# A change to a kernel

A Trainium2 kernel in raw Bass. Each change is traced through the code before it is run; then its result is given, and at the end why.

## The inputs

From the reference program:

~~~python
D_MODEL = 1024
BATCH = 1
SEQ = 256
DEPTH = 2
GRID_W = 64
CTX_LEN = 256
N_MIXERS = 4
D_FF = -(-8 * D_MODEL // (3 * 256)) * 256
DEEPNORM_ALPHA = (2 * DEPTH) ** 0.25
DEEPNORM_BETA = (8 * DEPTH) ** -0.25
LN_EPS = 1e-5
RMS_EPS = 1e-6
ROPE_BASE = 10000.0
CHUNK = 64
NEG_INF = -1e30
RET_HEADS = 4
RET_DK = D_MODEL // RET_HEADS
RET_DV = 2 * RET_DK
NA_HEADS = 16
NA_DH = D_MODEL // NA_HEADS
NA_WIN_ROWS = 8
NA_WIN_COLS = 16
NA_QBLOCK_W = 16
NA_BAND_W = NA_QBLOCK_W + NA_WIN_COLS
MLA_HEADS = 16
MLA_NOPE = 64
MLA_ROPE = 32
MLA_V = 64
MLA_Q_LORA = 512
MLA_KV_LORA = 256
MLA_QBLOCK = 128
HG_EXPAND = 128
HG_HEADS = D_MODEL // HG_EXPAND
HG_DI = D_MODEL // HG_HEADS
HG_FDIM = HG_HEADS * HG_EXPAND
DN_HEADS = 8
DN_HEAD_DIM = 128
DN_WIDTH = DN_HEADS * DN_HEAD_DIM
DN_CONV = 4
DN_CHUNK = 64
DA_HEADS = 12
DA_HEAD_DIM = 64
DA_WIDTH = DA_HEADS * DA_HEAD_DIM
DA_PATTERNS = ((128, 1), (512, 4), (2048, 16))
DA_BLOCK = 128
ALIBI_MAX_EXP = 8.0
D_FF_2 = 2816
N_ADA = 9
def setup_inputs(seed=0):
    out = dict(first_inputs(seed))
    for name, value in second_inputs(seed + 1).items():
        if name != "x":
            out[name + "_2"] = value
    return out
def setup_inputs(seed=0):
    import zlib
    import numpy as np
    out = dict(_drawn_inputs(seed))
    spreads = {}
    factors = {'ada_b': 5.332,
     'ln_g': 2.697,
     'na_rpb': 8.0,
     'ln_ffn1_2': 8.0,
     'ln_mix_2': 8.0,
     'ln_ffn2_2': 8.0,
     'a_log_2': 2.702,
     'dn_norm_2': 8.0,
     'final_norm_2': 2.832}
    for name, (base, spread) in spreads.items():
        noise = np.random.default_rng([zlib.crc32(name.encode()), seed]).standard_normal(out[name].shape)
        drawn = base * np.exp(spread * noise) if base else spread * noise
        out[name] = __import__('jax').numpy.asarray(drawn.astype(out[name].dtype))
    for name, factor in factors.items():
        out[name] = (out[name] * factor).astype(out[name].dtype)
    return out
~~~

## The kernel

This version passes the check below. Parts that the changes do not touch are left out, as marked.

~~~python
from contextlib import ExitStack, contextmanager
import numpy as np
import concourse.bass as bass
from concourse import mybir
F32 = mybir.dt.float32
F32R = mybir.dt.float32r
ALU = mybir.AluOpType
ACT = mybir.ActivationFunctionType
AX = mybir.AxisListType
P = 128
T = 256
D = 1024
KD = D // P
# ... lines 14 to 17 left out
RMS_EPS = 1e-6
RING = 4
SIDE1 = 768
# ... lines 21 to 23 left out
NA_H, NA_COLS, GRID = 16, 31, 64
DN_H = 8
DA_H, DA_DH = 12, 64
DA_W = DA_H * DA_DH
HALF = P // 2
NLEV = 7
TRI = 3 * P
IN_Z, IN_BA = 3 * D, 4 * D
# ... lines 32 to 36 left out
    ident = np.eye(P)
    ones = np.ones((P, P))
# ... lines 39 to 41 left out
    rows, cols = (t // GRID).astype(np.float32), (t % GRID).astype(np.float32)
# ... lines 43 to 62 left out
        row, col = (p % HALF)[:, None] >> j, np.arange(HALF)[None, :] >> j
        low = (row // 2 == col // 2) & (row % 2 == 1) & (col % 2 == 0)
# ... lines 65 to 69 left out
class Program:
    def __init__(self, nc, counted):
# ... lines 72 to 76 left out
        self.last = {}
        self.loops = []
        self.n_loops = 0
        self.eng = {"pe": nc.tensor, "dve": nc.vector, "act": nc.scalar, "pool": nc.gpsimd, "sp": nc.sync}
        for engine in ("pe", "dve", "act", "pool"):
            self.sem("done_" + engine, engine)
            self.last[engine] = ("done_" + engine,)
            self.sem("settled_" + engine)
        self.sem("settled_sp")
    def sem(self, name, owner=None):
        self.sems[name] = self.nc.alloc_semaphore(name)
        self.base[name] = 0
        self.owner[name] = owner
        return name
# ... lines 91 to 97 left out
    def now(self, engine):
        return [self.at(name) for name in self.last[engine]]
    def wait(self, engine, *values):
        for v in values:
            if v is not None and not (isinstance(v[1], int) and v[1] <= 0):
                self.eng[engine].wait_ge(self.sems[v[0]], v[1])
    def up(self, ins, name, n=1):
        ins.then_inc(self.sems[name], n)
        self.base[name] += n
        if self.owner[name]:
            self.last[self.owner[name]] = (name,)
        return self.at(name)
    def settle(self, engine):
        self.eng[engine].sem_inc(self.sems["settled_" + engine], 1)
# ... lines 112 to 116 left out
    def fence(self):
        now = {e: self.now(e) for e in self.last}
        for e in now:
            self.wait(e, *[v for o in now for v in now[o]])
# ... lines 121 to 124 left out
        before = dict(self.base)
# ... lines 126 to 140 left out
def build(nc, a, out, slopes, upto=99):
    p = Program(nc, slopes)
    V, S, G, TE, SY = nc.vector, nc.scalar, nc.gpsimd, nc.tensor, nc.sync
    fixed = ExitStack()
    def sb(stack, name, shape, dt=F32):
        return stack.enter_context(nc.sbuf_tensor(name, shape, dt))
# ... lines 147 to 153 left out
    sq = sb(fixed, "squares", [P, KD, T])
    table0 = sb(fixed, "ident_ones", [P, 2 * P])
    ident, ones = table0[:, 0:P], table0[:, P:2 * P]
    par = sb(fixed, "vectors", [P, 6, P])
    cact = sb(fixed, "silu_c", [P, 3 * KD])
    mods1 = sb(fixed, "modulation_1", [P, 2, 6 * KD, 2])
    mods2 = sb(fixed, "modulation_2", [P, 2, 9 * KD])
    cur = sb(fixed, "modulation_now", [P, 9 * KD])
# ... lines 162 to 166 left out
    banks = [nc.alloc_psum_tensor(f"bank{i}", [P, 512], F32) for i in range(8)]
    GB = [[banks[0], banks[1]], [banks[2], banks[3]]]
    AB = banks[4:8]
    arrived = [p.sem(f"weights_arrived{i}") for i in range(RING)]
    slot_read = [p.sem(f"slot_read{i}", "dve") for i in range(RING)]
    used = [p.sem(f"weights_used{i}", "pe") for i in range(2)]
    evac = [p.sem(f"evacuated{i}", "dve") for i in range(2)]
    vecs = p.sem("vectors_arrived")
    st = {"slot": 0, "pair": 0, "set": 0, "staged": [], "side": []}
    def load(parts):
# ... lines 177 to 182 stand in the diff
            tot = sum(x.shape[2] for x in parts)
            dst = raw[s][:, 0:kc * tot].rearrange("p (k c) -> p k c", k=kc)[:, :, off:off + c]
            p.up(SY.dma_start(dst, ap), arrived[s], 16)
            off += c
        return s, parts[0].shape[1] * off
    def stage(parts):
        s, n = load(parts)
        b = st["pair"]
        st["pair"] = 1 - b
        hi, lo, src = w_hi[b][:, 0:n], w_lo[b][:, 0:n], raw[s][:, 0:n]
        t = act(hi, src, ACT.Copy, after=[p.at(arrived[s]), p.at(used[b])])
        dve(V.tensor_tensor, lo, src, hi.bitcast(F32), ALU.subtract, after=[t], also=slot_read[s])
        st["staged"].append((s, b, parts[0].shape[1]))
    def slab(compute, evacuate, keep_set=False):
# ... lines 197 to 200 left out
        p.wait("pe", p.at(slot_read[s]), p.at(evac[i]))
        w = [x[b][:, :].rearrange("p (k c) -> p k c", k=kc) if kc * (SLOT // kc) == SLOT
             else x[b][:, 0:kc * (SLOT // kc)].rearrange("p (k c) -> p k c", k=kc) for x in (w_hi, w_lo)]
        last = compute(w, GB[i], b)
# ... lines 205 to 209 left out
    def wview(b, kc, c):
        return [x[b][:, 0:kc * c].rearrange("p (k c) -> p k c", k=kc) for x in (w_hi, w_lo)]
    def passes(out_, l, r, first, last):
        TE.matmul(out_, l[0], r[0], start=first, stop=False)
        TE.matmul(out_, l[0], r[1], start=False, stop=False)
        return TE.matmul(out_, l[1], r[0], start=False, stop=last)
    def feature_major(out_, w, c0, act_, toks, kc=KD, k0=0, first=True, last=True):
        for k in range(kc):
            m = passes(out_, [x[:, k, c0:c0 + P] for x in w], [x[:, k0 + k, toks] for x in act_],
                       first and k == 0, last and k == kc - 1)
        return m
    def token_major(out_, w, c0, c1, act_, tok0, kc=KD):
# ... lines 222 to 225 left out
    def stream(n, parts, one, m=RING, side=None):
# ... lines 227 to 243 left out
    def wv(ap):
        return ap.rearrange("(k p) n -> p k n", p=P)
    def cols(v, c0, n):
        return v[:, :, bass.ds(c0, n)]
# ... lines 248 to 275 left out
    x_in = p.sem("tokens_arrived")
    for g, srcs in enumerate(groups):
        r0 = 0
        for s_ in srcs:
            vector_load(rows[r0:r0 + s_.shape[0], g, :], s_)
            r0 += s_.shape[0]
    for half, src in enumerate((a["x"], a["ctx"])):
        p.up(SY.dma_start(tok[:, half, :, :], src[0].rearrange("(a p) n -> p a n", p=P)), x_in, 16)
    p.wait("pe", p.at(vecs))
    for g, srcs in enumerate(groups):
        r0 = sum(s_.shape[0] for s_ in srcs)
        t = p.do("pe", TE.transpose, AB[g % 4][:, 0:r0], rows[0:r0, g, :], ident[0:r0, 0:r0],
                 after=[*p.now("dve")] if g >= 4 else [])
        dve(V.tensor_copy, par[:, g, 0:r0], AB[g % 4][:, 0:r0], after=[t])
        if g == 0:
            act(cact[:, :], par[:, 0, 0:3 * KD], ACT.Silu, after=[*p.now("dve")])
    for e in ("dve", "act"):
# ... lines 293 to 299 stand in the diff
                st["set"] = 1 - i
                ws = raw[s][:, :].rearrange("p (k c) -> p k c", k=KD)
                p.wait("pe", p.at(arrived[s]), p.at(slot_read[(s - 2) % RING]))
                for k in range(KD):
                    m = TE.matmul(GB[i][0][0:2, 0:T], cact[:, k:k + KD + 1:KD], ws[:, k, :], start=k == 0,
                                  stop=k == KD - 1)
# ... lines 306 to 320 stand in the diff
    def side_steps(wk, c0, width, vec_cols):
        def step(k):
            i = k % 2
            buf = side_w[i][:, 0:width]
            p.wait("sp", p.at(side_read[i]))
            p.up(SY.dma_start(buf, wk[:, k, bass.ds(c0, width)]), side_in[i], 16)
            p.wait("dve", p.at(side_in[i]), *p.now("dve"), *p.now("pe") if k == 0 else [])
            for n, v in enumerate(vec_cols):
                acc, c = side_acc[:, n * width:(n + 1) * width], cact[:, v + k:v + k + 1]
                also = side_read[i] if n == len(vec_cols) - 1 else None
# ... lines 331 to 335 left out
    def side_finish(width, dst, bias):
        n = width // P
        bank, raised = GB[st["set"]][0], evac[st["set"]]
# ... lines 339 to 350 left out
    def rsqrt(dst, src, scale, eps, after):
        t = dve(V.tensor_scalar, dst, src, scale, eps, ALU.mult, ALU.add, after=after)
        t = act(dst, dst, ACT.Sqrt, after=[t])
        return dve(V.reciprocal, dst, dst, after=[t])
    def bc(x, n):
        return x.unsqueeze(1).broadcast_to([P, n, x.shape[1]])
    def layer_norm(hx, gcol, bcol):
# ... lines 358 to 360 left out
        for q in range(2):
            x = hx[:, 4 * q:4 * q + 4, :]
            t = dve(V.tensor_tensor, x, x, bc(stat[0][:, 0:T], 4), ALU.subtract, after=[t])
            t2 = act(sq[:, 4 * q:4 * q + 4, :], x, ACT.Square, after=[t], settled=True)
        p.wait("pe", t2)
# ... lines 366 to 377 left out
        return dve(V.tensor_tensor, lo, tmp, hi.bitcast(F32), ALU.subtract, after=[t, th])
    def split(x, hi, lo, after, settled=False):
        th = act(hi, x, ACT.Copy, after=after, settled=settled)
        return dve(V.tensor_tensor, lo, x, hi.bitcast(F32), ALU.subtract, after=[th])
    def feed_forward(gate_up, w_down, act_, out_one, side=None):
# ... lines 383 to 390 left out
                def compute(_, bank, __):
                    for c in range(2):
                        m = feature_major(bank[0][:, c * T:(c + 1) * T], w, c * P, act_, slice(0, T))
                    return m
                def evacuate(bank, t, raised):
                    t1 = act(gate[q][:, :], bank[0][:, 0:T], ACT.Silu, after=[t])
                    t2 = dve(V.tensor_tensor, prod[q][:, :], gate[q][:, :], bank[0][:, T:2 * T], ALU.mult,
                             after=[t1], also=raised)
                    hi, lo = (x[:, bass.ds(i, 1), :].rearrange("p a t -> p (a t)") for x in mid)
                    split(prod[q][:, :], hi, lo, [t2], settled=True)
# ... lines 401 to 406 left out
            def parts(i, j):
                return [cols(wd[j % 2], i * 2 * P + (j // 2) * P, P)]
# ... lines 409 to 415 left out
                    def compute(_, bank, __):
                        return feature_major(bank[0][:, (j // 2) * T:(j // 2 + 1) * T], w, 0, mid, slice(0, T),
                                             kc=HK, k0=(j % 2) * HK, first=j % 2 == 0, last=j % 2 == 1)
                    def evacuate(bank, t, raised):
                        out_one(i * 2, bank[0][:, 0:T], t, None)
                        out_one(i * 2 + 1, bank[0][:, T:2 * T], t, raised)
# ... lines 422 to 438 left out
    def nm():
        names[0] += 1
        return f"tmp{names[0]}"
    cosT, sinT, dist, colwin = t1tab[:, 0:T], t1tab[:, T:2 * T], t1tab[:, 2 * T:4 * T], t1tab[:, 4 * T:4 * T + GRID]
    tab_t = p.up(SY.dma_start(t1tab[:, :], a["table1"]), p.sem("table1_arrived"), 16)
    pad_d = nc.dram_tensor("rpb_padded", [NA_H, 7, 2 * GRID], F32)
    exp_d = nc.dram_tensor("rpb_expanded", [GRID, NA_H * 7, GRID], F32)
    bias_sem = p.sem("bias_tables")
    t = pool(G.memset, pad[:, :], 0.0)
    p.wait("pool", t)
    for hh in range(NA_H):
# ... lines 450 to 452 left out
    t = p.up(G.dma_start(pad_d[:, :, :].rearrange("h j c -> (h j) c"), pad[:, :]), bias_sem, 16)
    p.wait("pool", t)
    with p.loop(GRID) as c:
        p.up(G.dma_start(exp_d[bass.ds(c, 1), :, :].rearrange("o r c -> (o r) c"),
                         pad_d[:, :, bass.ds(GRID - 1 - c, GRID)].rearrange("h j c -> (h j) c")), bias_sem, 16)
    bias_t = p.at(bias_sem)
    p.wait("pe", p.at(x_in))
    for half in range(2):
        for tt in range(2):
# ... lines 462 to 472 left out
    def tail(layer, half, w13, w2, side=None):
# ... lines 474 to 476 left out
        with ExitStack() as f:
# ... lines 478 to 483 left out
            def out_one(c, psum, t, raised):
                hc = hx[:, bass.ds(c, 1), :].rearrange("p a t -> p (a t)")
                g_ = small[:, 0:1]
                t0 = dve(V.tensor_copy, g_, cur[:, bass.ds(c + 5 * KD, 1)], after=[*p.now("dve")])
                t0 = dve(V.tensor_scalar, hc, hc, ALPHA, None, ALU.mult)
                dve(V.scalar_tensor_tensor, hc, psum, g_, hc, ALU.mult, ALU.add, after=[t, t0], also=raised)
            w13v = wv(w13)
            feed_forward([w13v[:, :, 0:FF], w13v[:, :, FF:2 * FF]], wv(w2), af, out_one, side)
        layer_norm(hx, gb(C_LNG, 1), gb(C_LNB, 1))
# ... lines 493 to 515 stand in the diff
        tmp = stat[1:3]
        both_modulated(0, am, [x[:, 0:T] for x in tmp])
        dve(V.memset, y[:, :, :], 0.0)
        lg = small[:, 8:16]
        t = act(lg, ret_dec[:, :], ACT.Exp, after=[p.at(vecs)])
        dve(V.tensor_scalar, lg, lg, -1.0, None, ALU.mult, after=[t])
        Pc = sb(f, "ret_probs_ctx", [P, 2, T])
        Pm = sb(f, "ret_probs", [P, 4, T])
        o = sb(f, "ret_out", [P, 4, 2 * T])
# ... lines 525 to 539 stand in the diff
                stage([cols(wi, hd * RET_DK, RET_DK)])
                for which, dst in enumerate((q, k_)):
                    nxt = [cols(wi, hd * RET_DK + D, RET_DK)] if which == 0 else \
                          [cols(wi, hd * RET_DV + 2 * D, T)]
                    stage(nxt)
                    w = wview(st["staged"][0][1], KD, T)
                    def compute(_, bank, __):
                        for c in range(2):
                            m = feature_major(bank[c][:, :], w, c * P, am, slice(0, 2 * T))
                        return m
                    def evacuate(bank, t, raised):
# ... lines 551 to 553 left out
                        A, B = tmp[0], tmp[1]
                        t1 = dve(V.tensor_tensor, A[:, 0:T], x1, cosT, ALU.mult, after=[t, tab_t, *p.now("dve"), *p.now("act")])
                        t1 = dve(V.tensor_tensor, A[:, T:2 * T], x2, sinT, ALU.mult)
                        t1 = dve(V.tensor_tensor, B[:, 0:T], x1, sinT, ALU.mult)
                        t1 = dve(V.tensor_tensor, B[:, T:2 * T], x2, cosT, ALU.mult)
# ... lines 559 to 562 left out
                for j in range(2):
# ... lines 564 to 568 left out
                    def compute(_, bank, __):
                        for tt in range(4):
                            m = token_major(bank[tt // 2][:, (tt % 2) * T:(tt % 2 + 1) * T], w, 0, T, am, tt * P)
                        return m
                    def evacuate(bank, t, raised):
                        for c in range(2):
                            dve(V.tensor_copy, v[:, 2 * c:2 * c + 2, j * T:(j + 1) * T],
                                bank[c][:, :].rearrange("p (a n) -> p a n", a=2), after=[t],
                                also=raised if c else None)
# ... lines 578 to 582 left out
                A, B = tmp[0][:, :], tmp[1][:, :]
# ... lines 584 to 623 left out
                p.wait("pe", t2)
# ... lines 625 to 627 left out
            with ExitStack() as g2:
# ... lines 629 to 631 left out
                for j in range(2):
                    stage([cols(wi, hd * RET_DV + (4 * D + T), T)] if j == 0 else [cols(wo_h, 0, T)])
                    w = wview(st["staged"][0][1], KD, T)
                    def compute(_, bank, __):
                        for c in range(2):
                            m = feature_major(bank[c][:, :], w, c * P, am, slice(0, 2 * T))
                        return m
                    def evacuate(bank, t, raised):
                        for c in range(2):
                            A = tmp[c][:, :]
# ... lines 642 to 652 left out
                    def compute(_, bank, __):
                        for c in range(2):
                            m = feature_major(bank[c][:, :], w, c * P, z, slice(0, 2 * T), kc=4)
                        return m
                    def evacuate(bank, t, raised):
                        for c in range(2):
                            yc = y[:, 2 * j + c, :]
                            dve(V.tensor_tensor, yc, yc, bank[c][:, :], ALU.add, after=[t],
                                also=raised if c else None)
# ... lines 662 to 665 left out
        for half in range(2):
# ... lines 667 to 672 left out
    def dump(src):
        with ExitStack() as f:
            rows_out = [sb(f, nm(), [P, D]) for _ in range(2)]
            for tt in range(2):
# ... lines 677 to 682 left out
                p.wait("sp", t)
                p.up(SY.dma_start(out[0, tt * P:(tt + 1) * P, :], rows_out[tt][:, :]), stored, 16)
            p.wait("sp", p.at(stored))
            p.wait("pool", p.at(bias_sem))
    stored = p.sem("stored")
# ... lines 688 to 692 left out
        st["side"] = side_steps(wv(a["ada_w_2"][layer]), block * SW, SW, (2 * KD,))
# ... lines 694 to 700 left out
    def attention(pairs, parts, project, bias_of, bias_done, scores, chunks, probs, transposed, value_pair, values, dst,
                  side=None):
        def one_pair(n, even, ahead, further):
# ... lines 704 to 706 left out
            p.wait("pe", p.at(evac[st["set"] ^ 1]), p.at(bias_done))
# ... lines 708 to 741 left out
            for e in range(2):
                p.wait("pe", *tT[2 * e:2 * e + 2], p.at(raised))
# ... lines 744 to 769 left out
    with ExitStack() as f:
# ... lines 771 to 775 left out
        k_ = sb(f, nm(), [P, 2 * T])
# ... lines 777 to 784 left out
            def compute(_, bank, __):
                for tt in range(4):
                    m = token_major(bank[tt // 2][:, (tt % 2) * T:(tt % 2 + 1) * T], w, 0, T, am, tt * P)
                return m
            def evacuate(bank, t, raised):
                for c in range(2):
                    dve(V.tensor_copy, v[:, 2 * c:2 * c + 2, bass.ds(i * T, T)],
                        bank[c][:, :].rearrange("p (a n) -> p a n", a=2), after=[t], also=raised if c else None)
            slab(compute, evacuate)
        stream(4, lambda i: [cols(wq, i * T + 2 * D, T)], values)
        u_sem = p.sem("na_bias_arrived")
        u_done = p.sem("na_bias_ready", "pool")
        p.wait("pool", bias_t)
        ex = exp_d[:, :, :].rearrange("c (g e j) k -> g c e j k", g=NA_H // 2, e=2)
        def na_bias(n, free):
            p.wait("pool", *free)
            for half in range(2):
                for e in range(2):
                    src = ex[bass.ds(n, 1), :, e, 1 - half:7 - half, :].rearrange("g c j k -> c (g j) k")
                    p.up(G.dma_start(U[half * GRID:(half + 1) * GRID, e, :, :], src), u_sem, 16)
            u = U[:, :, :, :].rearrange("p e j k -> p (e j) k")
            pool(G.tensor_tensor, out=u, in0=u, in1=bc(colwin, 12), op=ALU.add, after=[p.at(u_sem), tab_t], also=u_done)
        def na_project(n):
            w = wview(st["staged"][0][1], KD, T)
            def compute(_, bank, __):
                feature_major(bank[0][:, 0:T], w, 0, am, slice(0, T))
                return feature_major(bank[1][:, :], w, P, am, slice(0, 2 * T))
            def evacuate(bank, t, raised):
                t1 = act(k_[:, :], bank[1][:, :], ACT.Copy, after=[t])
                dve(V.tensor_scalar, q[:, :], bank[0][:, 0:T], (D // NA_H) ** -0.5, None, ALU.mult, after=[t, t1],
                    also=raised)
# ... lines 816 to 833 left out
        dve(V.tensor_scalar, hx, hx, ALPHA, None, ALU.mult, after=[*p.now("dve")])
        p.wait("dve", *p.now("dve"))
        p.wait("pe", *p.now("dve"))
        def residual(src, wvw, kc, hx, gate_cols, scale=None):
            def one(i):
                w = wview(st["staged"][0][1], kc, T)
                def compute(_, bank, __):
                    for c in range(2):
                        m = feature_major(bank[0][:, c * T:(c + 1) * T], w, c * P, src, slice(0, T), kc=kc)
                    return m
# ... lines 844 to 864 left out
    p.wait("sp", *[v for e in p.last for v in p.now(e)])
    tab2 = p.up(SY.dma_start(t2tab[:, :], a["table2"]), p.sem("table2_arrived"), 16)
# ... lines 867 to 871 left out
    da_dist, da_lnc, gt_m, le_m, incl, strict = (take(n) for n in (TRI, TRI, P, T, TRI, TRI))
# ... lines 873 to 884 left out
    cw_l = sb(b2, "conv_now", [P, 4, 3, DN_H])
# ... lines 886 to 892 left out
    def normed(hx, j, am, tmp):
        t = rms_scale(hx, stat[0][:, 0:T])
        t = dve(V.tensor_tensor, sq[:, :, :], hx, bc(stat[0][:, 0:T], KD), ALU.mult, after=[t, *p.now("pe")])
        for k in range(KD):
            sh, sc = cur[:, 3 * j * KD + k:3 * j * KD + k + 1], cur[:, (3 * j + 1) * KD + k:(3 * j + 1) * KD + k + 1]
# ... lines 898 to 901 left out
    def macaron(l, j, wg, wu, wd):
        with ExitStack() as f:
            am = [sb(f, nm(), [P, KD, T], F32R) for _ in range(2)]
            tmp = [sb(f, nm(), [P, T]) for _ in range(2)]
            normed(h, j, am, tmp)
            def out_one(c, psum, t, raised):
                hc = h[:, bass.ds(c, 1), :].rearrange("p a t -> p (a t)")
                g_ = small[:, 0:1]
                t0 = dve(V.tensor_copy, g_, cur[:, bass.ds(c + (3 * j + 2) * KD, 1)], after=[*p.now("dve")])
                dve(V.scalar_tensor_tensor, hc, psum, g_, hc, ALU.mult, ALU.add, after=[t, t0], also=raised)
# ... lines 912 to 917 stand in the diff
            u = [sb(f, nm(), [P, KD, T], F32R) for _ in range(2)]
            tmp = [sb(f, nm(), [P, T]) for _ in range(2)]
            ya = sb(f, "branch_a", [P, KD, T])
            zo = sb(f, "dn_gate_out", [P, DN_H, T])
            beta = sb(f, "beta", [P, 2, DN_H])
            gdec = sb(f, "log_decay", [P, 2, DN_H])
            rk = sb(f, "key_scale", [P, 2, 2, DN_H])
            rqb = sb(f, "query_scale_beta", [P, 2, 2, DN_H])
            normed(h, 1, u, tmp)
            wi = lv(a["w_in_2"], l)
# ... lines 928 to 930 left out
            def compute(_, bank, __):
                for tt in range(2):
                    m = token_major(bank[0][:, tt * 16:(tt + 1) * 16], wba, 0, 16, u, tt * P)
                return m
            def evacuate(bank, t, raised):
                dve(V.tensor_copy, ba[:, :, :].rearrange("p a n -> p (a n)"), bank[0][:, 0:32], after=[t], also=raised)
# ... lines 937 to 958 left out
            with ExitStack() as f2:
                vb = sb(f2, "dn_v_beta", [P, DN_H, 2, P])
                MT = sb(f2, "dn_m_t", [P, DN_H, TRI])
                Aqk = sb(f2, "dn_qk", [P, DN_H, TRI])
                with ExitStack() as f3:
                    qa = sb(f3, "dn_q", [P, DN_H, T])
                    ka = sb(f3, "dn_k", [P, DN_H, T])
# ... lines 966 to 1069 stand in the diff
                    XTc = sb(f3, "inv_tiles_t", [P, 2, DN_H, HALF])
                    Y = [sb(f3, nm(), [P, DN_H, HALF]) for _ in range(2)]
                    fl = lambda x: x.rearrange("p a t -> p (a t)")
                    rows_of = [slice(0, HALF), slice(HALF, P)]
                    blk = [slice(i * HALF, (i + 1) * HALF) for i in range(DN_H)]
                    def each_tile(bank, lhs, rhs):
                        p.settle("pe")
# ... lines 1077 to 1091 left out
                    for j in range(1, NLEV - 1):
                        ty = []
                        for tt in range(2):
# ... lines 1095 to 1097 left out
                            ty.append(dve(V.tensor_tensor, Y[tt][:, :, :], AB[2 * tt][:, :].rearrange("p (a n) -> p a n", a=DN_H),
                                          bc(lev[j], DN_H), ALU.mult, after=[t]))
                        for tt in range(2):
                            p.wait("pe", ty[tt])
                            t1 = each_tile(AB[2 * tt + 1], lambda i, r_: XTc[r_, tt, i, :], lambda i, r_: Y[tt][r_, i, :])
                            t2 = each_tile(banks[2 * tt], lambda i, r_: Y[tt][r_, i, :], lambda i, r_: XTc[r_, tt, i, :])
                            x, xt = fl(Xc[:, tt]), fl(XTc[:, tt])
# ... lines 1105 to 1111 stand in the diff
                        for i in range(DN_H):
                            m = TE.matmul(AB[2 * tt][low, blk[i]], MT[top, i, tt * T + HALF:tt * T + P], Xc[top, tt, i, :],
                                          start=True, stop=True)
                        t = p.up(m, "done_pe")
                        ty[tt] = act(fl(Y[tt])[low, :], AB[2 * tt][low, :], ACT.Copy, after=[t])
                        for r_ in rows_of:
                            dve(V.tensor_copy, XT[r_, tt, :, r_], XTc[r_, tt], after=[joined[tt]])
# ... lines 1119 to 1129 left out
                    for gi in range(2):
                        h0 = 4 * gi
# ... lines 1132 to 1155 left out
                        for i in range(2):
                            s2_ = sq[:, 2 * i:2 * i + 2, :].rearrange("p a t -> p (a t)")
                            t1 = act(s2_, AB[2 + i][:, :], ACT.Square, after=[t])
                            p.wait("pe", t1)
# ... lines 1160 to 1170 left out
                    def compute(_, bank, __):
                        for c in range(2):
                            m = feature_major(bank[0][:, c * T:(c + 1) * T], w, c * P, src, slice(0, T), kc=kc)
                        return m
                    def evacuate(bank, t, raised):
                        dve(V.tensor_copy, dst[:, 2 * i:2 * i + 2, :].rearrange("p a t -> p (a t)"), bank[0][:, :],
                            after=[t], also=raised)
# ... lines 1178 to 1198 left out
                    def compute(_, bank, __):
                        for tt in range(2):
                            m = token_major(bank[0][:, tt * T:(tt + 1) * T], w, 0, T, u, tt * P)
                        return m
                    def evacuate(bank, t, raised):
                        dve(V.tensor_copy, v[:, :, i * T:(i + 1) * T], bank[0][:, :].rearrange("p (a n) -> p a n", a=2),
                            after=[t], also=raised)
# ... lines 1206 to 1214 left out
                    def compute(_, bank, __):
                        for c in range(2):
                            m = feature_major(bank[c][:, 0:T], w, c * P, u, slice(0, T))
                        return m
                    def evacuate(bank, t, raised):
                        t1 = act(qk[:, 1, :], bank[1][:, 0:T], ACT.Copy, after=[t])
                        dve(V.tensor_scalar, qk[:, 0, :], bank[0][:, 0:T], DA_DH ** -0.5, None, ALU.mult, after=[t, t1],
                            also=raised)
# ... lines 1223 to 1246 left out
                    def compute(_, bank, __):
                        for c in range(2):
                            m = feature_major(bank[0][:, c * T:(c + 1) * T], w, c * P, u, slice(0, T))
                        return m
# ... lines 1251 to 1263 left out
                    def compute(_, bank, __):
                        for c in range(2):
                            m = feature_major(bank[0][:, c * T:(c + 1) * T], w, c * P, mg, slice(0, T))
                        return m
# ... lines 1268 to 1318 left out
    for _ in range(2):
# ... lines 1320 to 1323 left out
~~~

## The check

Each version is built for the chip and then run in the instruction-level simulator with its race detector on. The run must end, and the outputs must be finite and agree with the reference within bounds. A version can fail by a data race, a semaphore race, a deadlock, NaN or inf, wrong values, a read of memory that it has not written, or a refusal by the build. The simulator fills memory that was never written with NaN and refuses most reads of bytes that still belong to an earlier tile.

## Change 1, to the kernel above

~~~diff
--- before.py
+++ after.py
@@ -177,6 +177,8 @@
         s = st["slot"]
         st["slot"] = (s + 1) % RING
         p.wait("sp", p.at(slot_read[s]))
+        if p.loops:
+            p.settle("sp")
         off = 0
         for ap in parts:
             kc, c = ap.shape[1], ap.shape[2]
@@ -293,7 +295,7 @@
         p.wait(e, p.at(vecs))
     def ada_first(wk, dst, bias):
         with ExitStack() as f:
-            row = sb(f, "modulation_rows", [2, 6 * D])
+            row = sb(f, "modulation_rows", [2, 2 * D])
             def one(n):
                 s, _ = load([cols(wk, n * T, T)])
                 i = st["set"]
@@ -306,15 +308,15 @@
                 t = p.up(m, "done_pe")
                 dve(V.tensor_copy, row[:, bass.ds(n * T, T)], GB[i][0][0:2, 0:T], after=[t], also=slot_read[s])
             p.wait("pe", *p.now("act"))
-            with p.loop(6 * KD // 2 // RING) as i:
+            with p.loop(2 * KD // 2 // RING) as i:
                 for j in range(RING):
                     one(i * RING + j)
             p.wait("pe", *p.now("dve"))
-            for n in range(6 * KD):
+            for n in range(2 * KD):
                 m = TE.transpose(AB[0][:, 2 * n:2 * n + 2], row[:, n * P:(n + 1) * P], ident[0:2, 0:2])
             t = p.up(m, "done_pe")
-            dve(V.tensor_tensor, dst, AB[0][:, 0:12 * KD].rearrange("p (n v) -> p n v", v=2),
-                bias.unsqueeze(2).broadcast_to([P, 6 * KD, 2]), ALU.add, after=[t])
+            dve(V.tensor_tensor, dst, AB[0][:, 0:4 * KD].rearrange("p (n v) -> p n v", v=2),
+                bias.unsqueeze(2).broadcast_to([P, 2 * KD, 2]), ALU.add, after=[t])
             p.fence()
     side_in = [p.sem(f"side_arrived{i}") for i in range(2)]
     side_read = [p.sem(f"side_read{i}", "dve") for i in range(2)]
@@ -493,23 +495,23 @@
         p.fence()
     def sb_half(half):
         return hb[:, bass.ds(half, 1), :, :].rearrange("p a k t -> p (a k) t")
-    def modulation_of(layer, vec):
-        t = dve(V.tensor_copy, cur[:, 0:6 * KD], mods1[:, layer, :, bass.ds(vec, 1)].rearrange("p c v -> p (c v)"),
-                after=[*p.now("dve")])
-        for c in (1, 4):
+    def modulation_of(layer, vec, n=6):
+        t = dve(V.tensor_copy, cur[:, 0:n * KD],
+                mods1[:, layer, 0:n * KD, bass.ds(vec, 1)].rearrange("p c v -> p (c v)"), after=[*p.now("dve")])
+        for c in (1, 4)[:n // 2]:
             t = dve(V.tensor_scalar, cur[:, c * KD:(c + 1) * KD], cur[:, c * KD:(c + 1) * KD], 1.0, None, ALU.add,
                     after=[t])
         return t
     def both_modulated(layer, am, tmp):
         for half in range(2):
-            t = modulation_of(layer, half)
+            t = modulation_of(layer, half, 2)
             p.wait("act", t)
             for k in range(KD):
                 sl = slice(half * T, (half + 1) * T)
                 split_affine(hb[:, half, k, :], cur[:, KD + k:KD + k + 1], cur[:, k:k + 1],
                              am[0][:, k, sl], am[1][:, k, sl], tmp[k % 2][:, :], [t])
             p.fence()
-    ada_first(wv(a["ada_w"][0]), mods1[:, 0, :, :], par[:, 1, 0:6 * KD])
+    ada_first(wv(a["ada_w"][0]), mods1[:, 0, 0:2 * KD, :], par[:, 1, 0:2 * KD])
     with ExitStack() as f:
         am = [sb(f, nm(), [P, KD, 2 * T], F32R) for _ in range(2)]
         y = sb(f, "mixer_out", [P, KD, 2 * T])
@@ -525,15 +527,18 @@
         p.fence()
         wi = wv(a["ret_w_in"])
         with p.loop(RET_H) as hd:
-            nq = SIDE1 // P
-            for g_ in range(2):
-                s_ = side_steps(wv(a["ada_w"][1]), (hd * 2 + g_) * SIDE1, SIDE1, (0, KD))
-                st["side"] += [lambda x=x, y=y: (x(), y()) for x, y in zip(s_[::2], s_[1::2])]
-                end = lambda g_=g_: side_finish(
-                    SIDE1, [mods1[:, 1, bass.ds((hd * 2 + g_) * nq, nq), v_:v_ + 1].rearrange("p n v -> p (n v)")
-                            for v_ in range(2)], par[:, 1, bass.ds((hd * 2 + g_) * nq + 6 * KD, nq)])
-                if g_ == 0:
-                    st["side"].append(end)
+            end = None
+            for layer, width, c0 in ((1, SIDE1, 0), (1, SIDE1, 0), (0, D // 2, 2 * KD), (0, D // 2, 2 * KD)):
+                g_ = len(st["side"]) // 2 % 2
+                nq = width // P
+                chunk = (hd * 2 + g_) * nq + c0
+                steps = side_steps(wv(a["ada_w"][layer]), chunk * P, width, (0, KD))
+                if end:
+                    steps[0] = lambda end=end, x=steps[0]: (end(), x())
+                st["side"] += [lambda x=steps[i:i + 4]: [y() for y in x] for i in (0, 4)]
+                end = lambda layer=layer, width=width, chunk=chunk, nq=nq: side_finish(
+                    width, [mods1[:, layer, bass.ds(chunk, nq), v_:v_ + 1].rearrange("p n v -> p (n v)")
+                            for v_ in range(2)], par[:, 1, bass.ds(chunk + 6 * KD * layer, nq)])
             with ExitStack() as g1:
                 q, k_ = (h[:, 4 * i:4 * i + 4, :].rearrange("p (c a) t -> p c (a t)", a=2) for i in range(2))
                 v = sb(g1, nm(), [P, 4, RET_DV])
@@ -912,6 +917,9 @@
             feed_forward([lv(wg, l), lv(wu, l)], lv(wd, l), am, out_one)
             p.fence()
     KB = DA_W // P
+    conv_read = [p.sem(n, "act") for n in ("conv_qk_read", "conv_v_read")]
+    prep_a, prep_d = p.sem("head_qk_ready", "act"), p.sem("head_steps_ready", "dve")
+    head_done = [p.sem(f"head_done{b}", "dve") for b in range(2)]
     da_done = p.sem("da_bias_ready", "dve")
     def mixer(l):
         with ExitStack() as f:
@@ -966,104 +974,134 @@
                     with ExitStack() as f4:
                         cin = sb(f4, "conv_in", [P, 3, T + 3])
                         cy = sb(f4, "conv_out", [P, 3, T])
-                        vf = sb(f4, "dn_v", [P, T])
                         cw = sb(f4, "taps", [P, 4, 3])
                         dve(V.memset, cin[:, :, 0:3], 0.0)
                         p.fence()
-                        with p.loop(DN_H) as hd:
-                            stage([cols(wi, hd * P, P), cols(wi, hd * P + D, P)])
-                            stage([cols(wi, hd * P + 2 * D, P), cols(wi, hd * P + IN_Z, P)])
-                            dve(V.tensor_copy, cw[:, :, :], cw_l[:, :, :, bass.ds(hd, 1)].rearrange("p j x h -> p j (x h)"))
-                            for j in range(2):
-                                w = wview(st["staged"][0][1], KD, T)
-                                def compute(_, bank, __):
-                                    for c in range(2):
-                                        m = feature_major(bank[0][:, c * T:(c + 1) * T], w, c * P, u, slice(0, T))
-                                    return m
-                                def evacuate(bank, t, raised):
-                                    if j == 0:
-                                        dve(V.tensor_copy, cin[:, 0:2, 3:], bank[0][:, :].rearrange("p (a t) -> p a t", a=2),
-                                            after=[t], also=raised)
+                        row = lambda x, hd: x[:, bass.ds(hd, 1), 0:T].rearrange("p a t -> p (a t)")
+                        def parts(hd, j):
+                            c = (2 * D, IN_Z) if j else (0, D)
+                            return [cols(wi, hd * P + c[0], P), cols(wi, hd * P + c[1], P)]
+                        def convolve(xs, t, reader, raised=None):
+                            for jj in range(4):
+                                for x in xs:
+                                    src, tap = cin[:, x, jj:jj + T], cw[:, jj, x:x + 1]
+                                    if jj == 0:
+                                        t1 = dve(V.tensor_scalar, cy[:, x, :], src, tap, None, ALU.mult, after=[*t, reader],
+                                                 also=raised)
                                     else:
-                                        t1 = act(zo[:, bass.ds(hd, 1), :].rearrange("p a t -> p (a t)"),
-                                                 bank[0][:, T:2 * T], ACT.Silu, after=[t], settled=True)
-                                        dve(V.tensor_copy, cin[:, 2, 3:], bank[0][:, 0:T], after=[t, t1], also=raised)
-                                slab(compute, evacuate)
-                                for x in ((0, 1) if j == 0 else (2,)):
-                                    t = dve(V.tensor_scalar, cy[:, x, :], cin[:, x, 0:T], cw[:, 0, x:x + 1], None, ALU.mult,
-                                            after=[*p.now("dve")])
-                                    for jj in range(1, 4):
-                                        t = dve(V.scalar_tensor_tensor, cy[:, x, :], cin[:, x, jj:jj + T],
-                                                cw[:, jj, x:x + 1], cy[:, x, :], ALU.mult, ALU.add, after=[t])
-                            act(qa[:, bass.ds(hd, 1), :].rearrange("p a t -> p (a t)"), cy[:, 0, :], ACT.Silu, after=[t], settled=True)
-                            act(ka[:, bass.ds(hd, 1), :].rearrange("p a t -> p (a t)"), cy[:, 1, :], ACT.Silu)
-                            t = act(vf[:, :], cy[:, 2, :], ACT.Silu)
-                            p.wait("pe", t)
-                            for tt in range(2):
-                                m = TE.transpose(AB[0][:, tt * P:(tt + 1) * P], vf[:, tt * P:(tt + 1) * P], ident)
-                            t = p.up(m, "done_pe")
-                            t = dve(V.tensor_copy, vb[:, bass.ds(hd, 1), :, :].rearrange("p a b n -> p (a b) n"),
-                                    AB[0][:, 0:T].rearrange("p (a n) -> p a n", a=2), after=[t])
-                            p.fence()
-                    for tt in range(2):
-                        x = vb[:, :, tt, :]
-                        t = dve(V.tensor_tensor, x, x, beta[:, tt, :].unsqueeze(2).broadcast_to([P, DN_H, P]), ALU.mult)
+                                        t1 = dve(V.scalar_tensor_tensor, cy[:, x, :], src, tap, cy[:, x, :], ALU.mult,
+                                                 ALU.add, after=[tt_[x]])
+                                    tt_[x] = t1
+                        tt_ = {}
+                        def one(hd, j):
+                            w = wview(st["staged"][0][1], KD, T)
+                            def compute(_, bank, __):
+                                for c in range(2):
+                                    m = feature_major(bank[c][:, 0:T], w, c * P, u, slice(0, T))
+                                return m
+                            def evacuate(bank, t, raised):
+                                silu = lambda dst, src, after, **k_: act(dst, src, ACT.Silu, after=after, settled=True, **k_)
+                                if j == 0:
+                                    t1 = dve(V.tensor_copy, cw[:, :, :],
+                                             cw_l[:, :, :, bass.ds(hd, 1)].rearrange("p j x h -> p j (x h)"))
+                                    dve(V.tensor_copy, cin[:, 0, 3:], bank[0][:, 0:T], after=[t])
+                                    t2 = dve(V.tensor_copy, cin[:, 1, 3:], bank[1][:, 0:T], also=raised)
+                                    convolve((0, 1), [t1, t2], p.at(conv_read[0]))
+                                    silu(row(qa, hd), cy[:, 0, :], [tt_[1]])
+                                    silu(row(ka, hd), cy[:, 1, :], [], also=conv_read[0])
+                                else:
+                                    t2 = dve(V.tensor_copy, cin[:, 2, 3:], bank[0][:, 0:T], after=[t])
+                                    t1 = silu(row(zo, hd), bank[1][:, 0:T], [t])
+                                    convolve((2,), [t1, t2], p.at(conv_read[1]), raised)
+                                    silu(row(Aqk, hd), cy[:, 2, :], [tt_[2]], also=conv_read[1])
+                            slab(compute, evacuate)
+                        def two_heads(i, last):
+                            for j in range(4):
+                                if j < 3:
+                                    stage(parts(i * 2 + (j + 1) // 2, (j + 1) % 2))
+                                elif not last:
+                                    stage(parts(i * 2 + 2, 0))
+                                one(i * 2 + j // 2, j % 2)
+                        stage(parts(0, 0))
+                        with p.loop(DN_H // 2 - 1) as i:
+                            two_heads(i, False)
+                        two_heads(DN_H // 2 - 1, True)
+                    p.wait("pe", *p.now("act"))
+                    for n in range(4):
+                        tt, h0 = n // 2, (n % 2) * 4
+                        for i in range(4):
+                            m = TE.transpose(AB[n][:, i * P:(i + 1) * P], Aqk[:, h0 + i, tt * P:(tt + 1) * P], ident)
+                        t = p.up(m, "done_pe")
+                        dve(V.tensor_tensor, vb[:, h0:h0 + 4, tt, :], AB[n][:, :].rearrange("p (a n) -> p a n", a=4),
+                            beta[:, tt, h0:h0 + 4].unsqueeze(2).broadcast_to([P, 4, P]), ALU.mult, after=[t])
                     for n, src in enumerate((qa, ka)):
-                        t = act(sq[:, :, :], src[:, :, :], ACT.Square, after=[*p.now("pe")])
+                        t = act(sq[:, :, :], src[:, :, :], ACT.Square, after=[*p.now("pe"), *p.now("act")])
                         p.wait("pe", t)
                         for tt in range(2):
                             for hh in range(DN_H):
                                 c = (n * 2 + tt) * DN_H + hh
-                                m = TE.matmul(AB[0][:, c:c + 1], sq[:, hh, tt * P:(tt + 1) * P], ones[:, 0:1],
+                                m = TE.matmul(banks[0][:, c:c + 1], sq[:, hh, tt * P:(tt + 1) * P], ones[:, 0:1],
                                               start=True, stop=True)
                         t = p.up(m, "done_pe")
                     fl4 = lambda x: x.rearrange("p a b n -> p (a b n)")
-                    t = rsqrt(fl4(rk[:, :, :, :]), AB[0][:, 0:4 * DN_H], 1.0, RMS_EPS, [t])
+                    t = rsqrt(fl4(rk[:, :, :, :]), banks[0][:, 0:4 * DN_H], 1.0, RMS_EPS, [t])
                     dve(V.tensor_scalar, rqb[:, 0, :, :], rk[:, 0, :, :], P ** -0.5, None, ALU.mult, after=[t])
                     dve(V.tensor_tensor, rqb[:, 1, :, :], rk[:, 1, :, :], beta[:, :, :], ALU.mult, after=[t])
                     p.fence()
                     with ExitStack() as f4:
-                        G0 = sb(f4, "decay_steps", [P, TRI])
-                        E = sb(f4, "decay_exp", [P, TRI])
-                        Eb = [sb(f4, nm(), [P, TRI]) for _ in range(2)]
-                        sc = sb(f4, "head_scalars", [P, 2, 4])
-                        qh = sb(f4, nm(), [P, 2, T])
-                        with p.loop(DN_H) as hd:
-                            one_h = bass.ds(hd, 1)
-                            dve(V.tensor_copy, sc[:, :, 0:1], gdec[:, :, one_h])
-                            dve(V.tensor_copy, sc[:, :, 1:2], rk[:, 1, :, one_h])
-                            dve(V.tensor_copy, sc[:, :, 2:3], rqb[:, 0, :, one_h])
-                            t = dve(V.tensor_copy, sc[:, :, 3:4], rqb[:, 1, :, one_h])
-                            act(qh[:, 0, :], qa[:, one_h, :].rearrange("p a t -> p (a t)"), ACT.Copy, settled=True)
-                            act(qh[:, 1, :], ka[:, one_h, :].rearrange("p a t -> p (a t)"), ACT.Copy)
-                            dve(V.tensor_scalar, G0[:, 0:T], le_m, sc[:, 0, 0:1], None, ALU.mult, after=[t])
-                            t = dve(V.tensor_scalar, G0[:, T:TRI], le_m[:, 0:P], sc[:, 1, 0:1], None, ALU.mult)
-                            p.wait("pe", t)
-                            TE.matmul(AB[0][:, 0:T], gt_m, G0[:, 0:T], start=True, stop=False)
-                            TE.matmul(AB[0][:, P:T], ones, G0[:, T:TRI], start=False, stop=True)
-                            m = TE.matmul(AB[0][:, T:TRI], gt_m, G0[:, T:TRI], start=True, stop=True)
+                        two_of = lambda name, shape: [sb(f4, f"{name}{b}", shape) for b in range(2)]
+                        G0, E = two_of("decay_steps", [P, TRI]), two_of("decay_exp", [P, TRI])
+                        Eb = [two_of(f"decay_masked{n}", [P, TRI]) for n in range(2)]
+                        sc = two_of("head_scalars", [P, 2, 4])
+                        qh = two_of("head_qk", [P, 2, T])
+                        bank_of = [AB, banks[0:4]]
+                        def prepare(hd, b):
+                            one_h, free = bass.ds(hd, 1), p.at(head_done[b])
+                            for n, x in enumerate((gdec[:, :, one_h], rk[:, 1, :, one_h], rqb[:, 0, :, one_h],
+                                                   rqb[:, 1, :, one_h])):
+                                t = dve(V.tensor_copy, sc[b][:, :, n:n + 1], x, after=[free])
+                            act(qh[b][:, 0, :], qa[:, one_h, :].rearrange("p a t -> p (a t)"), ACT.Copy, after=[free],
+                                settled=True)
+                            act(qh[b][:, 1, :], ka[:, one_h, :].rearrange("p a t -> p (a t)"), ACT.Copy, also=prep_a)
+                            dve(V.tensor_scalar, G0[b][:, 0:T], le_m, sc[b][:, 0, 0:1], None, ALU.mult, after=[t])
+                            dve(V.tensor_scalar, G0[b][:, T:TRI], le_m[:, 0:P], sc[b][:, 1, 0:1], None, ALU.mult, also=prep_d)
+                        def one_head(hd, b, last):
+                            one_h, bank = bass.ds(hd, 1), bank_of[b]
+                            p.wait("pe", p.at(prep_d), p.at(head_done[b]))
+                            TE.matmul(bank[0][:, 0:T], gt_m, G0[b][:, 0:T], start=True, stop=False)
+                            TE.matmul(bank[0][:, P:T], ones, G0[b][:, T:TRI], start=False, stop=True)
+                            m = TE.matmul(bank[0][:, T:TRI], gt_m, G0[b][:, T:TRI], start=True, stop=True)
                             tD = p.up(m, "done_pe")
                             for n in range(2):
                                 for tt in range(2):
-                                    m = TE.matmul(AB[1][:, (2 * n + tt) * P:(2 * n + tt + 1) * P],
-                                                  sc[:, tt, 2 + n:3 + n].broadcast_to([P, P]), ident, start=True, stop=True)
-                            p.wait("pe", *p.now("act"))
-                            kk = qh[:, 1, :]
-                            for n, bank in ((0, AB[2]), (1, AB[3])):
-                                TE.matmul(bank[:, 0:T], kk[:, 0:P], qh[:, n, :], start=True, stop=True)
-                                m = TE.matmul(bank[:, T:TRI], kk[:, P:T], qh[:, n, P:T], start=True, stop=True)
+                                    m = TE.matmul(bank[1][:, (2 * n + tt) * P:(2 * n + tt + 1) * P],
+                                                  sc[b][:, tt, 2 + n:3 + n].broadcast_to([P, P]), ident, start=True, stop=True)
+                            p.wait("pe", p.at(prep_a))
+                            kk = qh[b][:, 1, :]
+                            for n in range(2):
+                                TE.matmul(bank[2 + n][:, 0:T], kk[:, 0:P], qh[b][:, n, :], start=True, stop=True)
+                                m = TE.matmul(bank[2 + n][:, T:TRI], kk[:, P:T], qh[b][:, n, P:T], start=True, stop=True)
                             tK = p.up(m, "done_pe")
-                            t = act(E[:, :], AB[0][:, 0:TRI], ACT.Exp, after=[tD])
+                            if not last:
+                                prepare(hd + 1, 1 - b)
+                            t = act(E[b][:, :], bank[0][:, 0:TRI], ACT.Exp, after=[tD])
                             for n, mask in ((0, incl), (1, strict)):
-                                dst = Aqk if n == 0 else MT
-                                t1 = pool(G.tensor_tensor, out=Eb[n][:, :], in0=E[:, :], in1=mask, op=ALU.mult, after=[t])
-                                fac = AB[1][:, n * T:(n + 1) * T]
-                                t2 = dve(V.tensor_tensor, Eb[n][:, 0:T], Eb[n][:, 0:T], fac, ALU.mult, after=[t1, tK])
-                                t2 = dve(V.tensor_tensor, Eb[n][:, T:TRI], Eb[n][:, T:TRI], fac[:, P:T], ALU.mult)
+                                dst, Em = (Aqk, MT)[n], Eb[n][b]
+                                t1 = pool(G.tensor_tensor, out=Em[:, :], in0=E[b][:, :], in1=mask, op=ALU.mult, after=[t])
+                                fac = bank[1][:, n * T:(n + 1) * T]
+                                dve(V.tensor_tensor, Em[:, 0:T], Em[:, 0:T], fac, ALU.mult, after=[t1, tK])
+                                t2 = dve(V.tensor_tensor, Em[:, T:TRI], Em[:, T:TRI], fac[:, P:T], ALU.mult)
                                 for tt, s_ in ((0, slice(0, T)), (1, slice(T, TRI))):
                                     dve(V.scalar_tensor_tensor, dst[:, one_h, s_].rearrange("p a t -> p (a t)"),
-                                        AB[2 + n][:, s_], sc[:, tt, 1:2], Eb[n][:, s_], ALU.mult, ALU.mult, after=[t2])
-                            p.fence()
+                                        bank[2 + n][:, s_], sc[b][:, tt, 1:2], Em[:, s_], ALU.mult, ALU.mult, after=[t2],
+                                        also=head_done[b] if n and tt else None)
+                        prepare(0, 0)
+                        with p.loop(DN_H // 2 - 1) as i:
+                            for b in range(2):
+                                one_head(i * 2 + b, b, False)
+                        for b in range(2):
+                            one_head(DN_H - 2 + b, b, b == 1)
+                        p.fence()
                 with ExitStack() as f3:
                     XT = sb(f3, "inv_t", [P, 2, DN_H, P])
                     Xc = sb(f3, "inv_tiles", [P, 2, DN_H, HALF])
@@ -1105,7 +1143,7 @@
                             dve(V.tensor_tensor, x, x, AB[2 * tt + 1][:, :], ALU.subtract, after=[t1])
                             joined[tt] = dve(V.tensor_tensor, xt, xt, banks[2 * tt][:, :], ALU.subtract, after=[t2])
                     top, low = rows_of
-                    t = pool(G.memset, XT[low, :, :, 0:HALF], 0.0)
+                    t = pool(G.memset, XT[low, :, :, 0:HALF], 0.0, settled=True)
                     for tt in range(2):
                         p.wait("pe", joined[tt])
                         p.settle("pe")
~~~

### Trace

1. Hunks in order.
- `load`: inside loops, an increment of `settled_sp` between the slot wait and the DMA.
- `ada_first`: `row` becomes [2, 2*D]; 2 trips, 16 transposes into `AB[0][:, 0:32]`.
- `modulation_of`: column count `n`; layer 0 fills only `mods1` columns 0..15 first.
- Retention loop: side work for layer 1 (768 wide, twice) and layer 0 (512 wide, twice).
- New semaphores `conv_read`, `prep_a`, `prep_d`, `head_done`.
- Convolution: streamed over heads, both `GB` banks per slab, V parked in `Aqk`.
- V transposes: batched in `AB[0..3]`, scaled into `vb`; norm sums move to `banks[0]`.
- Decay loop: double buffers, `AB` against `banks[0:4]`, no fence per head.
- `XT` memset: `settled=True`.

2. Does `ada_first` cover its range? `2*KD//2//RING` = 16//2//4 = 2 trips of 4 calls of 256 columns, which is 2048 = 2*D. Sixteen transposes of 128 use exactly that, and 32 PSUM columns equal `4 * KD`. `dst` and `bias` both have 16 columns. `both_modulated` asks `n=2`; `(1, 4)[:1]` is (1,), and it reads only `cur` columns 0..15, so shift and scale exist.

3. Who writes `mods1` layer 0 columns 16..47? With an empty list on entry, `g_ = len(st["side"])//2 % 2` sees lengths 0, 2, 4, 6: 0, 1, 0, 1. Layer 0 has nq = 4 and chunk = (hd*2+g_)*4+16: head 0 gives 16 and 20, head 1 gives 24 and 28, head 3 gives 40 and 44, ending at 47. Layer 1 has nq = 6: 0, 6, ..., 42, ending at 47. The bias index is `chunk + 6*KD*layer`, so 48 upward for layer 1. Weight column `chunk*P` matches. All are covered once.

4. Is `side_acc` overwritten before its finish? `steps[0] = lambda end=end, x=steps[0]: (end(), x())` runs the previous finish first. Step 0 then waits on `p.now("pe")`, which covers TensorE's reads of the accumulator. The defaults bind layer, width, chunk and nq, so there is no late binding. There are eight entries per head. The draining code and the final `end` call are left out.

5. Is the weight ring consistent over the convolution loop? One stage precedes it. Trip i stages (2i,1), (2i+1,0), (2i+1,1), (2i+2,0) and consumes (2i,0), (2i,1), (2i+1,0), (2i+1,1). Four slots, four pair flips and four set flips return every Python index to its entry value. Three trips give 12 stages, the tail 3, the prologue 1: 16 for 16 slabs. The last trip (i=2) stages head 6, part 0, which the tail consumes first.

6. Can `cin`, `cw` or `cy` be overwritten early or read stale? For j=0 the taps copy is t1 and the second `cin` copy t2; `after=[*t, reader]` waits for both, and the first `cin` copy lies between them on VectorE. Later taps wait on `tt_[x]`, which closes the same-engine read-after-write that the VectorE page warns about. `cy` 0 and 1 are reread only after `conv_read[0]`, raised by the second Silu on strict-FIFO ScalarE; `cy` 2 has `conv_read[1]`. Rewriting `cw` follows VectorE's own reads, with a weight-split subtract between; that subtract waits for ScalarE's copy, issued behind the Silu that waited for `tt_[2]`, so this same-engine write-after-read is closed too.

7. Is a PSUM bank released too soon? At j=0 `raised` sits on the `bank[1]` copy, after the `bank[0]` copy. At j=1 ScalarE reads `bank[1]`, VectorE reads `bank[0]`: different banks. `raised` rides the first convolution op, which waits t1 (Silu done) and t2. Thus the set returns only after both reads.

8. Are the V transposes ordered? TensorE waits `p.now("act")`, the last `conv_read[1]`, behind every write to `Aqk`. The four transposes per bank cover 512 columns; h0 is 0,4,0,4 with tt 0,0,1,1. The beta broadcast [P,4,P] matches, and the operation has one PSUM tensor input. `banks[0]` is written next; its last readers precede the ScalarE op already waited for, so that closes too. `Aqk` is overwritten as a decay result only after `p.fence()`. The second square waits on TensorE's reads of `sq`.

9. Decay counts, from zero. `prepare(0,0)` makes prep_a = prep_d = 1. Head 0 waits for 1, then prepares head 1, making 2, which head 1 waits for. In a middle trip head 2 waits prep_d 3 and `head_done[0]` 1, from head 0. Head 7 waits prep_d 8 and `head_done[1]` 3, and prepares nothing. No wait asks for an increment issued behind itself: ScalarE's `prepare(hd+1)` waits for head hd-1, whose VectorE work does not need the later Exp. No cycle.

10. Does `head_done[b]` cover all readers? It is raised by the last VectorE product, which follows tK (TensorE reads of `sc`, `G0`, `qh` finished) and t1 (both GpSimd masks, hence Exp and `bank[0]`). Rewriting `E[b]` comes on ScalarE after its own wait in `prepare`. GpSimd rewriting `Em` waits that Exp, so it inherits the order. TensorE waits `head_done[b]` before `bank[0]`. GpSimd touches SBUF only.

11. Could overlapping heads collide in a bank? Head 1 writes banks 0..3 while head 0 reads banks 4..7. Inside one head, Exp reads `bank[0]` after tD while TensorE moves to banks 1..3. VectorE waits tK before reading those. The accumulating pair in `bank[0]` completes before the third `start=True`, so clearing bits harms nothing.

12. Does the space fit? `G0`, `E`, `Eb`, `sc`, `qh` grow from about 8 KiB to 16 KiB per partition in the inner scope. The fixed allocations are partly left out, so no total can be formed. Earlier tenants of these bytes finish before the fence ahead of this scope.

13. Are the added settles harmful? The printed `settle` raises a semaphore that no printed line waits on; it sits after the slot wait. `act` taking `also` rests on left-out code; `pool` and `dve` already take it.

14. Weighing: no fault is found. The riskiest new access is `E[b]`, `Em` and bank reuse two heads later without a fence, closed by `also=head_done[b] if n and tt else None` together with `free` in `prepare`. What remains open is SBUF growth and the hidden side-work drain. The forecast is that the version passes.

Verdict before the run: it passes the check (chance of passing: 79 in 100).

### Result

The version passed the check.

## Why change 1 passed

A near version read memory that it had not written, or went out of bounds:

~~~text
RuntimeError: Attempt to read data for sbuf tensor modulation_1 (id: 19) accessed memory that's partially uninitialized
~~~

From that version to this one:

~~~diff
--- before.py
+++ after.py
@@ -496,8 +496,8 @@
     def sb_half(half):
         return hb[:, bass.ds(half, 1), :, :].rearrange("p a k t -> p (a k) t")
-    def modulation_of(layer, vec):
-        t = dve(V.tensor_copy, cur[:, 0:6 * KD], mods1[:, layer, :, bass.ds(vec, 1)].rearrange("p c v -> p (c v)"),
-                after=[*p.now("dve")])
-        for c in (1, 4):
+    def modulation_of(layer, vec, n=6):
+        t = dve(V.tensor_copy, cur[:, 0:n * KD],
+                mods1[:, layer, 0:n * KD, bass.ds(vec, 1)].rearrange("p c v -> p (c v)"), after=[*p.now("dve")])
+        for c in (1, 4)[:n // 2]:
             t = dve(V.tensor_scalar, cur[:, c * KD:(c + 1) * KD], cur[:, c * KD:(c + 1) * KD], 1.0, None, ALU.add,
                     after=[t])
@@ -505,5 +505,5 @@
     def both_modulated(layer, am, tmp):
         for half in range(2):
-            t = modulation_of(layer, half)
+            t = modulation_of(layer, half, 2)
             p.wait("act", t)
             for k in range(KD):
~~~

It could most easily have broken in `modulation_1`. `ada_first(..., mods1[:, 0, 0:2 * KD, :], ...)` now writes 16 of layer 0's 48 columns before `both_modulated(0, am, ...)` runs. Columns 16 to 47 are filled only later, by the side work of the retention loop: `chunk` is (hd*2+g_)*4+16, four columns each, eight chunks.

The line that keeps it right is `t = modulation_of(layer, half, 2)`, with `mods1[:, layer, 0:n * KD, ...]`. It copies columns 0 to 15, and `(1, 4)[:n // 2]` keeps only c = 1. The affine step reads `cur[:, KD + k:KD + k + 1]` and `cur[:, k:k + 1]`, so nothing above column 15 is needed.

The near version copied `mods1[:, layer, :, ...]`, all 48 columns, at that early point. Its message names `modulation_1` as "partially uninitialized", which fits 16 written columns of 48. The message names no instruction, but the two versions differ only in `modulation_of` and its call in `both_modulated`, so the reader is that early full copy. In the kernel before the change, the full copy was safe because `ada_first` filled `mods1[:, 0, :, :]`.

The deciding rule, that the simulator refuses most reads of unwritten bytes, this copy among them, comes from the check and the message.

On a chip. No chip run of this version is shown, and a pass in the simulator leaves that open.

The trace in hindsight. The forecast was right. Step 2 decided it: it matched "`both_modulated` asks `n=2`" with 16 written columns. Step 3 supplied the rest, recounted as columns 16 to 47 over four heads. The totals of 16 stages, of prep_d 3 and 8, and of head_done 1 and 3 also recount correctly. No conclusion of a step is proved false, but step 6 misworded one point: `cy` 0 and 1 are rewritten, not reread, only after `conv_read[0]`, since the Silu that raises it is itself their last reader. Step 14 named the decay buffers as the riskiest access and did not name the early copy of `mods1`. Step 4 rested on left-out lines for the drain, the last `end` call and the body of `side_finish`. Step 12 had no space total, and step 13 did not see how `act` takes `also`. The pass settles for the simulator that the space suffices, that `act` accepts `also`, and that the pending finishes run before their values are used.

To carry over. When a change moves part of a buffer's filling to a later phase, list every reader that runs before that phase and check that each one's slice has shrunk to the columns already written, whole-buffer copies included.
